# A change to a kernel

A Trainium2 kernel in Tile. Each change is traced through the code before it is run; then its result is given, and at the end why.

## The inputs

From the reference program:

~~~python
D_MODEL = 1024
BATCH = 1
SEQ = 512
DEPTH = 2
N_EVEN = (DEPTH + 1) // 2
N_ODD = DEPTH // 2
EPS = 1e-6
NEG_INF = -1e30
Q_BLOCK = 128
FOX_WIDTH = D_MODEL // 2
FOX_HEAD_DIM = 64
FOX_HEADS = FOX_WIDTH // FOX_HEAD_DIM
SC_WIDTH = D_MODEL - FOX_WIDTH
SC_GROUPS = SC_WIDTH // 64
SC_K = 3
AB_IN = 3 * FOX_WIDTH + FOX_HEADS + 3 * SC_WIDTH
LRU_WIDTH = D_MODEL
LRU_BW = 256
LRU_BLOCKS = LRU_WIDTH // LRU_BW
RG_CONV_K = 4
RG_C = 8.0
RG_MIN_RAD = 0.9
RG_MAX_RAD = 0.999
MEM_LEN = 256
MEM_HEADS = 4
MEM_HEAD_DIM = D_MODEL // MEM_HEADS
D_FF = ((8 * D_MODEL // 3 + 255) // 256) * 256
kernel_name = "fox_shortconv_rglru_sandwich_hybrid"
_drawn_inputs = setup_inputs
def setup_inputs(seed: int = 0) -> dict:
    key = jax.random.key(seed)
    ks = iter(jax.random.split(key, 40))
    dense = lambda shape, fan_in: jax.random.normal(next(ks), shape, jnp.float32) * (fan_in ** -0.5)
    gain = lambda shape: 1.0 + 0.02 * jax.random.normal(next(ks), shape, jnp.float32)
    small = lambda shape: 0.01 * jax.random.normal(next(ks), shape, jnp.float32)
    x = jax.random.normal(next(ks), (BATCH, SEQ, D_MODEL), jnp.float32)
    mem = jax.random.normal(next(ks), (BATCH, MEM_LEN, D_MODEL), jnp.float32)
    rad = jax.random.uniform(next(ks), (N_ODD, LRU_WIDTH), jnp.float32, RG_MIN_RAD, RG_MAX_RAD)
    c_lam = -jnp.log(jnp.expm1(-jnp.log(rad) / RG_C))
    return {
        "x": x,
        "mem": mem,
        "g_mix_pre": gain((DEPTH, D_MODEL)),
        "g_mix_post": gain((DEPTH, D_MODEL)),
        "g_cross_pre": gain((DEPTH, D_MODEL)),
        "g_mem": gain((DEPTH, D_MODEL)),
        "g_cross_post": gain((DEPTH, D_MODEL)),
        "g_ffn_pre": gain((DEPTH, D_MODEL)),
        "g_ffn_post": gain((DEPTH, D_MODEL)),
        "w_xq": dense((DEPTH, D_MODEL, D_MODEL), D_MODEL),
        "w_xkv": dense((DEPTH, D_MODEL, 2 * D_MODEL), D_MODEL),
        "w_xo": dense((DEPTH, D_MODEL, D_MODEL), D_MODEL),
        "w_ffn_gu": dense((DEPTH, D_MODEL, 2 * D_FF), D_MODEL),
        "w_ffn_down": dense((DEPTH, D_FF, D_MODEL), D_FF),
        "ab_w_in": dense((N_EVEN, D_MODEL, AB_IN), D_MODEL),
        "ab_b_f": jax.random.uniform(next(ks), (N_EVEN, FOX_HEADS), jnp.float32, 2.0, 5.0),
        "ab_conv_w": dense((N_EVEN, SC_K, SC_WIDTH), SC_K),
        "ab_w_out": dense((N_EVEN, D_MODEL, D_MODEL), D_MODEL),
        "c_w_in": dense((N_ODD, D_MODEL, 2 * LRU_WIDTH), D_MODEL),
        "c_conv_w": dense((N_ODD, RG_CONV_K, LRU_WIDTH), RG_CONV_K),
        "c_conv_b": small((N_ODD, LRU_WIDTH)),
        "c_w_a": dense((N_ODD, LRU_BLOCKS, LRU_BW, LRU_BW), LRU_BW),
        "c_b_a": small((N_ODD, LRU_BLOCKS, LRU_BW)),
        "c_w_i": dense((N_ODD, LRU_BLOCKS, LRU_BW, LRU_BW), LRU_BW),
        "c_b_i": small((N_ODD, LRU_BLOCKS, LRU_BW)),
        "c_lam": c_lam,
        "c_w_out": dense((N_ODD, LRU_WIDTH, D_MODEL), LRU_WIDTH),
    }
def setup_inputs(seed=0):
    import zlib
    import numpy as np
    out = dict(_drawn_inputs(seed))
    spreads = {}
    factors = {'g_mix_post': 2.845,
     'g_cross_pre': 3.239,
     'g_cross_post': 2.915,
     'g_ffn_pre': 2.957,
     'g_ffn_post': 4.167,
     'c_conv_b': 3.391,
     'c_b_a': 49.107,
     'c_b_i': 24.685}
    for name, (base, spread) in spreads.items():
        noise = np.random.default_rng([zlib.crc32(name.encode()), seed]).standard_normal(out[name].shape)
        drawn = base * np.exp(spread * noise) if base else spread * noise
        out[name] = __import__('jax').numpy.asarray(drawn.astype(out[name].dtype))
    for name, factor in factors.items():
        out[name] = (out[name] * factor).astype(out[name].dtype)
    return out
~~~

## The kernel

This version passes the check below. Parts that the changes do not touch are left out, as marked.

~~~python
from contextlib import ExitStack, nullcontext
import concourse.bass as bass
import concourse.tile as tile
from concourse import mybir
from concourse.masks import make_identity
from concourse._compat import with_exitstack
F32 = mybir.dt.float32
F32R = mybir.dt.float32r
BF16 = mybir.dt.bfloat16
AF = mybir.ActivationFunctionType
ALU = mybir.AluOpType
PE = mybir.EngineType.PE
P = 128
SEQ = 512
D = 1024
KT = D // P
NT = SEQ // P
MEM = 256
FF = 2816
NFF = FF // P
FOXW = 512
TAIL = 8
COPIES = 3
HOOKS = 0, 2
G = 14
SB = 8
GB = 6
WS = 4
MID = 3
WARM = 13
WARM2 = 4
WHI = 4
WLO = 4
EPS = 1e-6
GELU_C = 0.7978845608028654
RG_C = 8.0
@with_exitstack
def trunk_kernel(ctx: ExitStack, tc: tile.TileContext, a: dict, out: bass.AP):
    nc = tc.nc
    ctx.enter_context(tc.manual_schedule(engines={PE}))
    const = ctx.enter_context(tc.tile_pool(name="const", bufs=1))
    xpool = ctx.enter_context(tc.tile_pool(name="xpool", bufs=1))
    gpool = ctx.enter_context(tc.tile_pool(name="gpool", bufs=G))
    wst = ctx.enter_context(tc.tile_pool(name="wst", bufs=WS))
    wlo = ctx.enter_context(tc.tile_pool(name="wlo", bufs=WLO))
    whi = ctx.enter_context(tc.tile_pool(name="whi", bufs=WHI))
    gains = ctx.enter_context(tc.tile_pool(name="gains", bufs=GB))
    sp = ctx.enter_context(tc.tile_pool(name="sp", bufs=SB))
    tiny = ctx.enter_context(tc.tile_pool(name="tiny", bufs=20))
    psA = ctx.enter_context(tc.tile_pool(name="psA", bufs=4, space=bass.MemoryType.PSUM))
    psB = ctx.enter_context(tc.tile_pool(name="psB", bufs=4, space=bass.MemoryType.PSUM))
    dram = ctx.enter_context(tc.tile_pool(name="dram", bufs=1, space=bass.MemoryType.DRAM))
    def bankA():
        return psA.tile([P, 512], F32, tag="A", name="bA")
    def bankB():
        return psB.tile([P, 512], F32, tag="B", name="bB")
    def group(name):
        return gpool.tile([P, 4, 512], F32R, tag="g", name=name)
    def sbuf(name, n=512):
        return sp.tile([P, 516], F32, tag="s", name=name)[:, :n]
    def f(ap):
        return ap.bitcast(F32)
    ident = const.tile([P, P], F32, name="ident")
    make_identity(nc, ident)
    mask = const.tile([P, P], F32, name="mask")
# ... lines 66 to 70 left out
    junk = const.tile([P, 512], BF16, name="junk")
# ... lines 72 to 77 left out
    nhalf = const.tile([P, 1], F32, name="nhalf")
    nc.gpsimd.memset(nhalf, -0.5)
    x = [xpool.tile([P, D], F32, name=f"x{t}", tag=f"x{t}") for t in range(NT)]
    def load_x(t):
        nc.sync.dma_start(out=x[t], in_=a["x"][0, t * P:(t + 1) * P, :])
    def load_gain(ap, engine=nc.scalar):
        gs = []
        for hf in range(2):
            g = gains.tile([P, 512], F32, tag="gain", name="gain")
            engine.dma_start(out=g, in_=ap[hf * 512:(hf + 1) * 512].partition_broadcast(P))
            gs.append(g)
        return gs
    def split_w(st, nk, c):
        hi = whi.tile([P, nk, c], F32R, tag="wh", name="wh")
        lo = wlo.tile([P, nk, c], F32R, tag="wl", name="wl")
        split_out(st, hi, lo)
        return hi, lo
    def load_raw(w, k0, nk, c0, c):
        st = wst.tile([P, nk, c], F32, tag="st", name="st")
        pace(nc.sync.dma_start(
            out=st, in_=w.rearrange("(k p) n -> p k n", p=P)[:, k0:k0 + nk, c0:c0 + c]
        ))
        return st
    def load_w(w, k0, nk, c0, c):
        return split_w(load_raw(w, k0, nk, c0, c), nk, c)
    def load_rows(w, k0, n, c0):
        lo, hi = group("rl"), group("rh")
        for j in range(0, n, 2):
            js = slice(j, j + 2)
            split_out(load_raw(w, k0 + j, 2, c0, 512), hi[:, js, :], lo[:, js, :])
        return hi, lo
# ... lines 109 to 111 left out
    def pace(load):
        loads[0] += 1
        if loads[0] > 0 and loads[0] % (COPIES + 1) and copies:
            with tc.issue_after(load.ins):
                copies.pop(0)()
    def spend(n, behind=None):
        if behind is not None:
            pool[0] = nc.gpsimd.tensor_copy(out=stats("at")[:, 0:1], in_=behind).ins
        for _ in range(min(n, len(adds))):
            with tc.issue_after(pool[0]):
                pool[0] = adds.pop(0)().ins
# ... lines 123 to 136 left out
    bf = const.tile([8, 1], F32, name="bf")
    chan = const.tile([P, P], F32, name="chan")
    def ch(name, i, n=1):
        return chan[:, off[name] + i:off[name] + i + n]
    def log1p(e, w, s):
        nc.vector.tensor_scalar_add(out=w, in0=e, scalar1=2.0)
        nc.vector.reciprocal(out=w, in_=w)
# ... lines 144 to 154 left out
    lamc = const.tile([P, 8], F32, name="lamc")
    lamh = const.tile([P, 8], F32, name="lamh")
    hba = const.tile([P, 16], F32, name="hba")
# ... lines 158 to 163 left out
        ps = bankB()
# ... lines 165 to 177 left out
    def sumsq(src, acc):
        nc.scalar.activation(out=junk, in_=src, func=AF.Square, accum_out=acc)
    def rstd(st):
        nc.vector.tensor_scalar(
            out=st[:, 2:3], in0=st[:, 0:1], scalar1=1.0 / D, scalar2=EPS,
            op0=ALU.mult, op1=ALU.add,
        )
        nc.vector.scalar_tensor_tensor(
            out=st[:, 3:4], in0=st[:, 1:2], scalar=1.0 / D, in1=st[:, 2:3],
            op0=ALU.mult, op1=ALU.add,
        )
        pool[0] = nc.gpsimd.tensor_tensor(out=st[:, 4:5], in0=st[:, 3:4], in1=nhalf, op=ALU.pow).ins
        return st[:, 4:5]
    def stats(name):
        return tiny.tile([P, 8], F32, tag="st", name=name)
    def row_stats(xt, both=False):
        st = stats("pre")
        for hf in range(2):
            src = xt[:, hf * 512:(hf + 1) * 512]
            if both and hf:
                nc.vector.tensor_tensor_reduce(
                    out=sbuf("sq"), in0=src, in1=src, scale=1.0, scalar=0.0, op0=ALU.mult, op1=ALU.add,
                    accum_out=st[:, hf:hf + 1],
                )
            else:
                sumsq(src, st[:, hf:hf + 1])
        return rstd(st)
    def scaled(xt, g, r):
        hs = []
        for hf in range(2):
            h = sbuf("h")
            sl = slice(hf * 512, (hf + 1) * 512)
            nc.vector.scalar_tensor_tensor(
                out=h, in0=xt[:, sl], scalar=r, in1=g[hf], op0=ALU.mult, op1=ALU.mult
            )
            hs.append(h)
        return hs
    def prenorm(xt, g):
        return scaled(xt, g, row_stats(xt))
    class Feat:
        def __init__(self, hi, lo):
            self.hi, self.lo = hi, lo
    def new_hT():
        hi = [group("hTh") for _ in range(2)]
        lo = [group("hTl") for _ in range(2)]
        ft = Feat([hi[k // 4][:, k % 4, :] for k in range(KT)], [lo[k // 4][:, k % 4, :] for k in range(KT)])
        ft.ghi, ft.glo, ft.raw = hi, lo, None
        return ft
    def new_quads():
        ft = Feat(None, None)
        ft.quads = [[group("hTq") for _ in range(2)] for _ in range(2)]
        ft.raw = None
        return ft
    def dst_T(hT, hf, t):
        if hT.hi:
            sl = slice(t * P, (t + 1) * P)
            return hT.ghi[hf][:, :, sl], hT.glo[hf][:, :, sl]
        q, c = hT.quads[hf][t // 2], t % 2 * P
        return q[:, :, c:c + P], q[:, :, 256 + c:256 + c + P]
    def half_T(hT, k, half):
        if hT.hi:
            cols = slice(half * 256, half * 256 + 256)
            return hT.hi[k][:, cols], hT.lo[k][:, cols]
        q = hT.quads[k // 4][half][:, k % 4, :]
        return q[:, 0:256], q[:, 256:512]
    def put_T(hT, t, hs, bank=bankB, halves=(0, 1)):
        for hf in halves:
            ps = bank()
# ... lines 246 to 260 left out
        ps = bankB()
# ... lines 262 to 272 left out
    def mm3(ps, wh, wl, xh, xl, first, last):
        nc.tensor.matmul(out=ps, lhsT=wh, rhs=xh, start=first, stop=False)
        nc.tensor.matmul(out=ps, lhsT=wh, rhs=xl, start=False, stop=False)
        nc.tensor.matmul(out=ps, lhsT=wl, rhs=xh, start=False, stop=last)
    def w_chunk(w, c0):
        return [load_w(w, 4 * kh, 4, c0, 256) for kh in range(2)]
    def ws_steps(w, c0, hT, then):
        ws = w_chunk(w, c0)
        banks = [bankA() for _ in range(2)]
        for kh in range(2):
            wh, wl = ws[kh]
            for m, ps in enumerate(banks):
                for kk in range(4):
                    k = 4 * kh + kk
                    ms = slice(m * P, (m + 1) * P)
                    mm3(ps, wh[:, kk, ms], wl[:, kk, ms], hT.hi[k], hT.lo[k], k == 0, k == KT - 1)
                    yield 1
        then(banks)
    def ws_gemm(w, c0, hT):
        got = []
        for _ in ws_steps(w, c0, hT, got.extend):
            pass
        return got
# ... lines 296 to 298 left out
        def advance():
            nonlocal need, done, alive
            done = 0
            try:
                need = next(side)
            except StopIteration:
                alive = False
# ... lines 306 to 342 left out
    class Winograd:
        def __init__(self, hT):
            self.hT = hT
        def sums(self):
# ... lines 347 to 360 left out
            return steps
        def split_steps(self, src, to):
            return (lambda: nc.scalar.copy(out=to[0], in_=src),
                    lambda: nc.vector.tensor_tensor(out=to[1], in0=src, in1=f(to[0]), op=ALU.subtract))
        def load(self, w, c0):
            raw = f(group("wr")).rearrange("p a (b c) -> p (a b) c", c=256)
            rows = w.rearrange("(k p) n -> p k n", p=P)
            r = raw[:, 0:4, :], raw[:, 4:8, :]
            for kh in range(2):
                pace(nc.sync.dma_start(out=r[kh], in_=rows[:, 4 * kh:4 * kh + 4, c0:c0 + 256]))
            return r
        def prepare(self, r):
# ... lines 373 to 375 left out
            tt = wst.tile([P, 4, 256], F32, tag="st", name="tt")
            def parts_g():
                g = group("wg").rearrange("p a (b c) -> p (a b) c", c=256)
                return g[:, 0:4, :], g[:, 4:8, :]
            def parts_w(n):
                return (whi.tile([P, 4, n], F32R, tag="wh", name="wh"),
                        wlo.tile([P, 4, n], F32R, tag="wl", name="wl"))
# ... lines 383 to 395 left out
        def stream(self, chunks, extra, then, side):
# ... lines 397 to 410 left out
                def do(*names):
                    for s in names:
                        if s in steps:
                            steps[s]()
                def product(ps, a, b):
                    (hi, lo), (wt, ms) = self.parts[a], ws[b]
                    for k in range(4):
                        mm3(ps, wt[0][:, k, ms], wt[1][:, k, ms], hi[:, k, :], lo[:, k, :], k == 0, k == 3)
                    return ps
# ... lines 420 to 448 left out
            tail()
    def split_out(src, hi, lo, scale=None):
        if scale is None:
            nc.scalar.copy(out=hi, in_=src)
            nc.vector.tensor_tensor(out=lo, in0=src, in1=f(hi), op=ALU.subtract)
        else:
            nc.scalar.mul(out=hi, in_=src, mul=scale)
            nc.vector.scalar_tensor_tensor(
                out=lo, in0=src, scalar=scale, in1=f(hi), op0=ALU.mult, op1=ALU.subtract
            )
    class OutProj:
        def __init__(self, w, y, nk, g_post, g_pre, hT, first=bankA, second=bankB, final=False):
            self.w, self.y, self.nk = w, y, nk
            self.gains = g_post, g_pre
            self.hT, self.final = hT, final
            self.first, self.second = first, second
            self.banks = None
            self.tails = {}
            self.gate = None
            self.hs = [None] * NT
        def mm(self, ps, t, wt, kk, k, first, last):
            ts = slice(t * P, (t + 1) * P)
            wh, wl = wt
            yh, yl = self.y.hi[k][:, ts], self.y.lo[k][:, ts]
            nc.tensor.matmul(out=ps, lhsT=yh, rhs=wh[:, kk, :], start=first, stop=False)
            nc.tensor.matmul(out=ps, lhsT=yh, rhs=wl[:, kk, :], start=False, stop=False)
            nc.tensor.matmul(out=ps, lhsT=yl, rhs=wh[:, kk, :], start=False, stop=last)
# ... lines 476 to 495 left out
        def half0(self, ks, first, last):
            for _ in self.half0_steps(ks, first, last):
                pass
        def load_tail(self, k):
            self.tails[k] = load_rows(self.w, k, min(4, self.nk - k), 512)
# ... lines 501 to 538 left out
        def next(self, t, after=()):
            with ExitStack() as order:
                for ins in after:
                    order.enter_context(tc.issue_after(ins))
                self.hs[t] = prenorm(x[t], self.g_pre)
        def transpose(self, t, bank=bankB):
            return put_T(self.hT, t, self.hs[t], bank)
        def hook(self, m):
            if m == HOOKS[0]:
                self.next(NT - 1, self.transpose(2))
            elif m == HOOKS[1]:
                self.transpose(3)
    class DownProj(OutProj):
        NJ = NFF // 2
        NG = (NFF + 3) // 4
        ORDER = (("a11", "b11"), ("a22", "t4"), ("n3", "t3"), ("s2", "t2"), ("n1", "t1"), ("a12", "b21"), ("n4", "b22"))
        RAW = {"b11": (0, 0), "b12": (0, 1), "b21": (1, 0), "b22": (1, 1)}
        A = {"a21": 0, "n3": 0, "a11": 1, "n1": 1, "a22": 2, "s2": 2, "n4": 2, "a12": 3}
        SUMS = {"n3": ("a21", "a11"), "s2": ("a22", "n3"), "n1": ("a11", "s2"), "n4": ("a12", "s2")}
        GROUPS = 0, 1, 2, 4, 3, 5
        KEPT = 4
        def __init__(self, layer, g_post, g_pre, hT, final):
            super().__init__(a["w_ffn_down"][layer], None, NFF, g_post, g_pre, hT, final=final)
            self.sums = {n: dram.tile([self.NJ * P, 512], F32, name=f"{n}_{layer}") for n in ("t1", "t2", "t3", "t4")}
            self.y = dram.tile([P, self.NG, 4, 2, 256], F32, name=f"y_{layer}")
            self.raw, self.parts, self.st, self.wt, self.stg = {}, {}, {}, {}, {}
            self.items = [(pr, i) for pr in self.ORDER for i in self.GROUPS]
            self.follow = self.follow_w = None
            self.hs_ = {}
        def rows(self, name, j0, j1):
            if name in self.RAW:
                t, c = self.RAW[name]
                return self.w.rearrange("(j t p) n -> t p j n", t=2, p=P)[t][:, j0:j1, c * 512:c * 512 + 512]
            return self.sums[name].rearrange("(j p) n -> p j n", p=P)[:, j0:j1, :]
        def plan(self):
            for js in ((0, 2), (2, 4), (4, 6), (6, 8), (8, self.NJ)):
                for to, frm, add in (("t3", "b12", "b22"), ("t2", "b11", "t3"), ("t4", "b21", "t2"), ("t1", "b11", "b12")):
                    copies.append(lambda to=to, frm=frm, js=js: nc.sync.dma_start(
                        out=self.rows(to, *js), in_=self.rows(frm, *js)))
                    adds.append(lambda to=to, add=add, js=js: nc.gpsimd.dma_start(
                        out=self.rows(to, *js), in_=self.rows(add, *js), accum_op=ALU.add))
        def raw_group(self, i):
            if i not in self.raw:
                self.raw[i] = f(group("yb"))
            return self.raw[i]
        def y_rows(self, jp):
            if jp >= self.NJ - 2:
                j = jp % 2 * 256
                v = self.raw_group(jp // 2)[:, :, j:j + 256].rearrange("p (m h) c -> p m h c", h=2)
            else:
                v = self.stg[jp] = wst.tile([P, 2, 2, 256], F32, tag="st", name="yr")
            return [v[:, m] for m in range(2)]
        def put_y(self, jp):
            if jp in self.stg:
                pool[0] = nc.gpsimd.dma_start(out=self.y[:, jp // 2, :, jp % 2, :],
                                              in_=self.stg[jp].rearrange("p m h c -> p (m h) c")).ins
                if jp:
                    spend(1)
        def load_y(self, i):
            if i == (self.NJ - 2) // 2:
                nc.gpsimd.dma_start(out=self.raw_group(i)[:, :, 0:256], in_=self.y[:, i, :, 0, :])
            else:
                nc.gpsimd.dma_start(out=self.raw_group(i), in_=self.y[:, i].rearrange("p o j c -> p o (j c)"))
        def width(self, i):
            return 256 * min(2, self.NJ - 2 * i)
        def operand(self, name, i):
            return self.raw[i][:, self.A[name], 0:self.width(i)]
        def sub(self, o, n):
            x_, y_ = self.SUMS[o]
            i = self.GROUPS[n]
            nc.vector.tensor_tensor(
                out=self.operand(o, i), in0=self.operand(x_, i), in1=self.operand(y_, i), op=ALU.subtract)
        def a_parts(self, u):
            (name, _), i = self.items[u]
            if u % 2 == 0:
                self.parts[u // 2] = group("ya")
            g, n = self.parts[u // 2], self.width(i)
            return self.operand(name, i), g[:, u % 2 * 2, 0:n], g[:, u % 2 * 2 + 1, 0:n]
        def hi_a(self, u):
            src, hi, _ = self.a_parts(u)
            nc.scalar.copy(out=hi, in_=src)
            self.hs_[u] = src, hi
        def lo_a(self, u):
            g = self.parts[u // 2]
            src, hi = self.hs_[u]
            nc.vector.tensor_tensor(out=g[:, u % 2 * 2 + 1, 0:src.shape[-1]], in0=src, in1=f(hi), op=ALU.subtract)
        def load_b(self, s):
            (_, name), i = self.items[s]
            j0, j1 = 2 * i, min(2 * i + 2, self.NJ)
            self.st[s] = wst.tile([P, j1 - j0, 512], F32, tag="st", name="st")
            nc.sync.dma_start(out=self.st[s], in_=self.rows(name, j0, j1))
        def hi_b(self, s):
# ... lines 631 to 635 left out
            if keep >= 0:
                if keep % 2 == 0:
                    self.kept = group("rh"), group("rl")
                self.wt[s] = [g[:, keep % 2 * 2:keep % 2 * 2 + n, :] for g in self.kept]
            else:
                self.wt[s] = [pool.tile([P, n, 512], F32R, tag=tag, name=tag) for pool, tag in ((whi, "wh"), (wlo, "wl"))]
            nc.scalar.copy(out=self.wt[s][0], in_=self.st[s])
        def lo_b(self, s):
            if s < len(self.items):
                hi, lo = self.wt[s]
                nc.vector.tensor_tensor(out=lo, in0=self.st[s], in1=f(hi), op=ALU.subtract)
        def hi_f(self, n):
            w, c0s = self.follow_w
            if n == 0:
                self.follow = [[None, None] for _ in c0s]
            c, kh = n // 2, n % 2
            st = load_raw(w, 4 * kh, 4, c0s[c], 256)
            hi = whi.tile([P, 4, 256], F32R, tag="wh", name="wh")
            lo = wlo.tile([P, 4, 256], F32R, tag="wl", name="wl")
            self.follow[c][kh] = hi, lo
            self.fst = getattr(self, "fst", []) + [st]
            nc.scalar.copy(out=hi, in_=st)
        def lo_f(self, n):
            hi, lo = self.follow[n // 2][n % 2]
            nc.vector.tensor_tensor(out=lo, in0=self.fst[n], in1=f(hi), op=ALU.subtract)
        def mms(self, s, ts, banks):
            (_, _), i = self.items[s]
            wh, wl = self.wt[s]
# ... lines 664 to 666 left out
            for jj in range(n):
                for t in ts:
                    cs = slice(jj * 256 + t * P, jj * 256 + t * P + P)
                    yh, yl = g[:, s % 2 * 2, cs], g[:, s % 2 * 2 + 1, cs]
                    nc.tensor.matmul(out=banks[t], lhsT=yh, rhs=wh[:, jj, :], start=first and jj == 0, stop=False)
                    nc.tensor.matmul(out=banks[t], lhsT=yh, rhs=wl[:, jj, :], start=False, stop=False)
                    nc.tensor.matmul(out=banks[t], lhsT=yl, rhs=wh[:, jj, :], start=False, stop=last and jj == n - 1)
        def square(self, t, hf, src):
            if t not in self.sq:
                self.sq[t] = stats("post")
            sumsq(src, self.sq[t][:, hf:hf + 1])
        def gain(self, hf, c, to=None):
            nc.vector.tensor_tensor(out=c if to is None else to, in0=c, in1=self.g_post[hf], op=ALU.mult)
        def root(self, t):
            self.r[t] = rstd(self.sq[t])
        def first_half(self, t):
            st = self.sq[t]
            nc.vector.tensor_scalar(out=st[:, 2:3], in0=st[:, 0:1], scalar1=1.0 / D, scalar2=EPS, op0=ALU.mult, op1=ALU.add)
        def last_root(self, t):
            st = self.sq[t]
            nc.scalar.activation(out=st[:, 3:4], in_=st[:, 1:2], func=AF.Sqrt, scale=1.0 / D, bias=st[:, 2:3])
            nc.vector.reciprocal(out=st[:, 4:5], in_=st[:, 3:4])
            self.r[t] = st[:, 4:5]
        def add(self, t, c):
            r = self.r[t]
            for hf in range(2):
                xs = x[t][:, hf * 512:(hf + 1) * 512]
                nc.vector.scalar_tensor_tensor(out=xs, in0=c[hf], scalar=r, in1=xs, op0=ALU.mult, op1=ALU.add)
                if self.final:
                    engine = nc.gpsimd if t < 2 else nc.scalar if (t, hf) == (3, 1) else nc.sync
                    engine.dma_start(out=out[0, t * P:(t + 1) * P, hf * 512:(hf + 1) * 512], in_=xs)
        def square_x(self, t):
            self.sq[t] = stats("pre")
            for hf in range(2):
                sumsq(x[t][:, hf * 512:(hf + 1) * 512], self.sq[t][:, hf:hf + 1])
        def scale(self, t):
            self.hs[t] = scaled(x[t], self.g_pre, self.r[t])
        def scale_raw(self, t):
            self.hs[t] = [sbuf("h") for _ in range(2)]
            for hf, h in enumerate(self.hs[t]):
                nc.scalar.mul(out=h, in_=x[t][:, hf * 512:(hf + 1) * 512], mul=self.r[t])
        def run(self):
            N, M, KEPT = self.NG, len(self.items), self.KEPT
# ... lines 710 to 713 left out
            self.sq, self.r = {}, {}
            g1, g2 = f(group("c1")), f(group("c2"))
            p1, q, v, c21 = ([g[:, 2 * h + t, :] for t in range(2)] for g in (g1, g2) for h in range(2))
            bk = {}
            at = {g: [] for g in range(M + 1)}
            def do(g, *fns):
                at[g].extend(fns)
            made = 3
            for g in range(M):
                if g + 2 <= M - KEPT:
                    do(g, lambda g=g: self.lo_b(g + 2))
                if g + 3 <= M - KEPT:
                    do(g, lambda g=g: self.hi_b(g + 3))
                for u in range(made, min(made + (2 if g < 2 else 1), M)):
                    do(g, lambda u=u: self.lo_a(u))
                    if u + 1 < M:
# ... lines 730 to 734 left out
            for n, (g, h) in enumerate(((36, 36), (36, 37), (37, 37))):
                do(g, lambda n=n: self.hi_b(M - 3 + n))
                do(h, lambda n=n: self.lo_b(M - 3 + n))
            do(N, lambda: [nc.scalar.copy(out=p1[t], in_=bk[0][t]) for t in range(2)])
            do(4 * N, lambda: [tt(q[t], bk[3][t], p1[t], ALU.subtract) for t in range(2)])
            do(4 * N + 1, lambda: [tt(v[t], bk[2][t], q[t], ALU.add) for t in range(2)])
# ... lines 741 to 759 left out
            if not self.final:
                do(6 * N + 1, lambda: self.lo_f(1))
            banks_of = bankB, bankB, bankA, bankA, bankB, bankA, bankB
            for g in range(M - KEPT + 1):
                p = g // N
# ... lines 765 to 775 left out
            def total(t):
                tt(q[t], bk[6][t], q[t], ALU.add)
                self.square(2 + t, 1, q[t])
# ... lines 779 to 785 left out
            if not more:
                self.first_half(3)
                nc.scalar.activation(out=junk[:, 0:1], in_=self.sq[3][:, 2:3], func=AF.Sqrt)
            if more:
                self.pairs(2, 3)
# ... lines 791 to 809 left out
            if more:
                self.square_x(3)
                self.scale(2)
                self.root(3)
        def pairs(self, *js):
            for j in js:
                put_T_pair(self.hT, self.hs, j, "gp")
        def hook(self, m):
            if m == 2:
                put_T(self.hT, 2, self.hs[2], halves=(0,))
                self.scale(3)
                put_T(self.hT, 2, self.hs[2], halves=(1,))
            elif m == 3:
                put_T(self.hT, 3, self.hs[3], halves=(1,))
        def mid(self, m):
            if m == 3:
                put_T(self.hT, 3, self.hs[3], halves=(0,))
    memT = dram.tile([P, KT, MEM], F32, name="memT")
    def memory_rows():
        mg = group("mem")
        for t in range(2):
            st = stats("mem")
            mt = [f(mg)[:, 2 * t + hf, :] for hf in range(2)]
            for hf in range(2):
                nc.sync.dma_start(
                    out=mt[hf], in_=a["mem"][0, t * P:(t + 1) * P, hf * 512:(hf + 1) * 512]
                )
                sumsq(mt[hf], st[:, hf:hf + 1])
            r = rstd(st)
            for hf in range(2):
                nc.vector.tensor_scalar_mul(out=mt[hf], in0=mt[hf], scalar1=r)
        return mg
    def memory_T(layer, bank):
        raw = f(group("mTr")).rearrange("p a (b c) -> p (a b) c", c=MEM)
        vm = [group("mT") for _ in range(2)]
        vhl = [vm[k // 4][:, k % 4, :] for k in range(KT)]
        if layer:
            nc.sync.dma_start(out=raw, in_=memT)
        else:
            mg = memory_rows()
        def turn(t):
            for hf in range(2):
                ps = bank()
                for j in range(4):
                    nc.tensor.transpose(
                        out=ps[:, j * P:(j + 1) * P], in_=f(mg)[:, 2 * t + hf, j * P:(j + 1) * P], identity=ident
                    )
                nc.scalar.copy(out=raw[:, hf * 4:hf * 4 + 4, t * P:(t + 1) * P], in_=ps.rearrange("p (k c) -> p k c", k=4))
        def parts(ks):
            for k in ks:
                g = ch("gm", 8 * layer + k)
                hi, lo = vhl[k][:, 0:MEM], vhl[k][:, MEM:]
                nc.scalar.mul(out=hi, in_=raw[:, k, :], mul=g)
                nc.vector.scalar_tensor_tensor(
                    out=lo, in0=raw[:, k, :], scalar=g, in1=f(hi), op0=ALU.mult, op1=ALU.subtract
                )
        def last():
            turn(1)
            nc.gpsimd.dma_start(out=memT, in_=raw)
            parts(range(KT))
        if layer:
            return vhl, (lambda: parts(range(4)), lambda: parts(range(4, KT)))
        return vhl, (lambda: turn(0), last)
    def memory_kv(layer, vhl, between):
        w = a["w_xkv"][layer]
        kh_, kl_ = group("kh"), group("kl")
        kh = kh_.rearrange("p a (b c) -> p (a b) c", c=MEM)
        kl = kl_.rearrange("p a (b c) -> p (a b) c", c=MEM)
        for c in range(4):
            ws = w_chunk(w, c * 256)
            s = sbuf("ks")
            for m in range(2):
                ps = bankA()
                ms = slice(m * P, (m + 1) * P)
                for k in range(KT):
                    wh, wl = ws[k // 4]
                    nc.tensor.matmul(out=ps, lhsT=wh[:, k % 4, ms], rhs=vhl[k], start=k == 0, stop=False)
                    nc.tensor.matmul(out=ps[:, 0:MEM], lhsT=wl[:, k % 4, ms], rhs=vhl[k][:, 0:MEM], start=False, stop=k == KT - 1)
                sm = s[:, m * MEM:(m + 1) * MEM]
                nc.scalar.copy(out=sm, in_=ps[:, MEM:])
                nc.vector.tensor_tensor(out=sm, in0=ps[:, 0:MEM], in1=sm, op=ALU.add)
            split_out(s, kh_[:, c, :], kl_[:, c, :])
        between()
        vh, vl = group("vh"), group("vl")
        for nh in range(2):
            banks = [bankA() for _ in range(2)]
            for k2 in range(0, KT, 2):
                wh, wl = load_w(w, k2, 2, D + nh * 512, 512)
                for kk in range(2):
                    k = k2 + kk
                    for j in range(2):
                        ts = slice(j * P, (j + 1) * P)
                        mh, ml = vhl[k][:, 0:MEM][:, ts], vhl[k][:, MEM:][:, ts]
                        nc.tensor.matmul(out=banks[j], lhsT=mh, rhs=wh[:, kk, :], start=k == 0, stop=False)
                        nc.tensor.matmul(out=banks[j], lhsT=mh, rhs=wl[:, kk, :], start=False, stop=False)
                        nc.tensor.matmul(out=banks[j], lhsT=ml, rhs=wh[:, kk, :], start=False, stop=k == KT - 1)
            for j in range(2):
                split_out(banks[j], vh[:, 2 * j + nh, :], vl[:, 2 * j + nh, :])
        return kh, kl, vh, vl
    def cross(layer, hT, kv, proj, hTf):
        kh, kl, vh, vl = kv
        wq = a["w_xq"][layer]
        scale = -1.0 / 16.0
        o = Feat([None] * KT, [None] * KT)
        qs, ps_, pts = {}, {}, {}
        def q_head(h):
            banks = ws_gemm(wq, h * 256, hT)
            q = group("q")
            for m in range(2):
                split_out(banks[m], q[:, m, :], q[:, 2 + m, :], scale)
            qs[h] = q
            spend(3, f(q)[:, 3, 511:512])
        def scores(h):
            q = qs[h]
            pt = f(group("p")).rearrange("p a (b c) -> p (a b) c", c=MEM)
            for i2 in range(2):
                ps = bankB().rearrange("p (i c) -> p i c", c=MEM)
                for i in range(2):
                    ts = slice((2 * i2 + i) * P, (2 * i2 + i + 1) * P)
                    for m in range(2):
                        k = 2 * h + m
                        qh, ql = q[:, m, ts], q[:, 2 + m, ts]
                        nc.tensor.matmul(out=ps[:, i, :], lhsT=qh, rhs=kh[:, k, :], start=m == 0, stop=False)
                        nc.tensor.matmul(out=ps[:, i, :], lhsT=qh, rhs=kl[:, k, :], start=False, stop=False)
                        nc.tensor.matmul(out=ps[:, i, :], lhsT=ql, rhs=kh[:, k, :], start=False, stop=m == 1)
                st = stats("sm")
                nc.vector.tensor_reduce(out=st[:, 0:2], in_=ps, op=ALU.min, axis=mybir.AxisListType.X)
                for i in range(2):
                    pi = pt[:, 2 * i2 + i, :]
                    nc.scalar.activation(
                        out=pi, in_=ps[:, i, :], func=AF.Exp, scale=-1.0, bias=st[:, i:i + 1],
                        accum_out=st[:, 2 + i:3 + i],
                    )
                nc.vector.reciprocal(out=st[:, 4:6], in_=st[:, 2:4])
                for i in range(2):
                    pi = pt[:, 2 * i2 + i, :]
                    nc.vector.tensor_scalar_mul(out=pi, in0=pi, scalar1=st[:, 4 + i:5 + i])
            ps_[h] = pt
        def transposes(h):
            pT = group("pT")
            for j in range(2):
                ps = bankB()
                for i in range(NT):
                    nc.tensor.transpose(
                        out=ps[:, i * P:(i + 1) * P], in_=ps_[h][:, i, j * P:(j + 1) * P], identity=ident
                    )
                split_out(ps, pT[:, j, :], pT[:, 2 + j, :])
            pts[h] = pT
        def av(h):
            og = group("o")
            for m in range(2):
                ps = bankB()
                c0 = h * 256 + m * P
                for j in range(2):
                    cs = slice(c0 % 512, c0 % 512 + P)
                    mm3(ps, vh[:, 2 * j + c0 // 512, cs], vl[:, 2 * j + c0 // 512, cs],
                        pts[h][:, j, :], pts[h][:, 2 + j, :], j == 0, j == 1)
                split_out(ps, og[:, m, :], og[:, 2 + m, :])
                o.hi[2 * h + m], o.lo[2 * h + m] = og[:, m, :], og[:, 2 + m, :]
        q_head(0)
        q_head(1)
        scores(0)
        q_head(2)
        transposes(0)
        scores(1)
        av(0)
        q_head(3)
        transposes(1)
        scores(2)
        av(1)
        scores(3)
        proj.y = o
        transposes(2)
        proj.half0((0,), True, False)
        av(2)
        proj.half0((2,), False, False)
        transposes(3)
        proj.half0((4,), False, False)
        av(3)
        proj.half0((6,), False, True)
        hTf.raw = [f(group("raw")) for _ in range(2)]
        proj.half1()
    def ffn(layer, hT, prev, proj):
        w = a["w_ffn_gu"][layer]
        def act(jp, s, ub):
            ym = proj.y_rows(jp)
            for m in range(2):
                nc.vector.tensor_tensor(out=ym[m], in0=pair(s[m]), in1=pair(ub[m]), op=ALU.mult)
            proj.put_y(jp)
        def pair(ap):
            return ap.rearrange("p (h c) -> p h c", c=256)
        def chunks(jp):
            s, y_ = [], []
            def gate(m, sl, ps, sb, op):
                if not s:
                    s.extend(sbuf("sw") for _ in range(2))
                nc.vector.tensor_tensor(out=s[m][:, sl], in0=ps, in1=sb, op=op)
                if sl.start == 0:
                    nc.scalar.activation(out=s[m], in_=s[m], func=AF.Silu)
            def up(m, sl, ps, sb, op):
                if not y_:
                    y_.extend(proj.y_rows(jp))
                hs = slice(sl.start // 256, sl.stop // 256)
                nc.vector.tensor_tensor(out=y_[m][:, hs], in0=pair(ps), in1=pair(sb), op=op)
                mult = lambda: nc.vector.tensor_tensor(out=y_[m], in0=y_[m], in1=pair(s[m]), op=ALU.mult)
                if m == 1:
                    mult()
                    proj.put_y(jp)
                return mult if sl.start == 0 else None
            return [(w, jp * 256, bankB, gate), (w, FF + jp * 256, bankA, up)]
        def side(left):
            if left == 1:
                proj.load_y(0)
            if left:
                return {}
            for i in (1, 2, 4, 3):
                proj.load_y(i)
            return {"a": lambda: (proj.hi_b(0), proj.hi_a(0), proj.hi_b(1), proj.lo_b(0), proj.lo_a(0)),
                    "c": lambda: (proj.hi_a(1), proj.hi_b(2), proj.lo_b(1), proj.lo_a(1)),
                    "d": lambda: (proj.hi_a(2), proj.lo_a(2), proj.hi_a(3))}
        gb, ub = ws_gemm_split([w_chunk(w, c0) for c0 in (0, FF)], hT, prev.hook)
        with tc.manual_schedule(engines={mybir.EngineType.Activation, mybir.EngineType.DVE, mybir.EngineType.Pool}):
            first = [sbuf("sw") for _ in range(2)]
            silu = lambda m: lambda: nc.scalar.activation(out=first[m], in_=gb[m], func=AF.Silu)
            Winograd(hT).stream([c for jp in range(1, NFF // 2) for c in chunks(jp)],
                                {"act0": silu(0), "act1": silu(1)}, lambda: act(0, first, ub), side)
            proj.run()
    def fox(proj):
        w = a["ab_w_in"][0]
        H = 8
        hT = new_hT()
        vg = [group("v") for _ in range(2)]
        vhl = [vg[t // 2].rearrange("p a b -> p (a b)")[:, (t % 2) * 1024:(t % 2) * 1024 + 1024] for t in range(NT)]
        banks = [bankA() for _ in range(NT)]
        wv = {}
        warm = banks[NT - 1]
        def warm_up(n):
            for _ in range(n):
                nc.tensor.transpose(out=warm[:, 0:P], in_=ident, identity=ident)
        warm_up(WARM)
        passes = {t: 0 for t in range(NT)}
        def mm_v(k0, t, which="hxw"):
            ts = slice(t * P, (t + 1) * P)
            wh, wl = wv[k0]
            for c in which:
                for kk in range(2):
                    k = k0 + kk
                    passes[t] += 1
                    nc.tensor.matmul(
                        out=banks[t], lhsT=(hT.lo if c == "x" else hT.hi)[k][:, ts],
                        rhs=(wl if c == "w" else wh)[:, kk, :], start=passes[t] == 1, stop=passes[t] == 3 * KT
                    )
            if passes[t] == 3 * KT:
                dst = vhl[t].rearrange("p (m s d) -> p m s d", s=4, d=64)
                src = banks[t].rearrange("p (m s d) -> p m s d", s=2, d=64)
                split_out(src, dst[:, :, 0::3, :], dst[:, :, 1:3, :])
        with tc.manual_schedule(engines={PE, mybir.EngineType.Activation, mybir.EngineType.DVE}):
            load_x(0)
            for hf in range(2):
                nc.sync.dma_start(out=grow[32 * hf:32 * hf + 1], in_=a["g_mix_pre"][0:1, hf * 512:hf * 512 + 512])
            raw = {}
            for k0 in range(0, KT, 2):
                raw[k0] = load_raw(w, k0, 2, 2 * FOXW, 512)
                if k0 == 2:
# ... lines 1074 to 1076 left out
            def whi_v(k0):
                hi = whi.tile([P, 2, 512], F32R, tag="wh", name="wh")
                lo = wlo.tile([P, 2, 512], F32R, tag="wl", name="wl")
                wv[k0] = hi, lo
                nc.scalar.copy(out=hi, in_=raw[k0])
            def wlo_v(k0):
                nc.vector.tensor_tensor(out=wv[k0][1], in0=raw[k0], in1=f(wv[k0][0]), op=ALU.subtract)
            nc.scalar.activation(out=junk[:, 0:1], in_=nhalf, func=AF.Square)
            g = bankB(), bankB()
            for hf in range(2):
                nc.tensor.matmul(out=g[hf], lhsT=pick[:, hf * P:hf * P + P], rhs=grow, start=True, stop=True)
# ... lines 1088 to 1120 left out
            mm_v(6, 1)
            for k0 in range(0, KT - 2, 2):
                mm_v(k0, 2)
            put_T(hT, 3, hs)
            mm_v(KT - 2, 2)
            for k0 in range(0, KT, 2):
                mm_v(k0, 3)
        loads[0] = 0
        setup_chan()
        st = load_raw(w, 0, KT, 3 * FOXW, 32)
        wf = whi.tile([P, KT, 64], F32R, tag="wh", name="wf")
        split_out(st, wf[:, :, 0:32], wf[:, :, 32:64])
        ps = bankA()
        for k in range(KT):
            nc.tensor.matmul(out=ps[0:64], lhsT=wf[:, k, :], rhs=hT.hi[k], start=k == 0, stop=False)
            nc.tensor.matmul(out=ps[0:64], lhsT=wf[:, k, :], rhs=hT.lo[k], start=False, stop=k == KT - 1)
        z, e, t1, t2 = (sbuf(n)[0:H] for n in ("z", "e", "t1", "t2"))
        proj.gate = nc.scalar.copy(out=e, in_=ps[32:32 + H]).ins
        nc.vector.scalar_tensor_tensor(
            out=z, in0=ps[0:H], scalar=bf, in1=e, op0=ALU.add, op1=ALU.add
        )
        nc.scalar.activation(out=e, in_=z, func=AF.Abs)
        nc.scalar.activation(out=e, in_=e, func=AF.Exp, scale=-1.0)
        log1p(e, t1, t2)
        nc.vector.scalar_tensor_tensor(
            out=z, in0=z, scalar=0.0, in1=e, op0=ALU.min, op1=ALU.subtract
        )
        nc.vector.memset(t1, 1.0)
# ... lines 1149 to 1151 left out
        cum = dram.tile([H, SEQ], F32, name="cum")
        nc.gpsimd.dma_start(out=cum, in_=e)
        y = Feat([None] * KT, [None] * KT)
        yg, qk, cs = {}, {}, {}
        done = set()
        TO = [(0, 0), (1, 0), (2, 0), (1, 384)]
        def y_group(m):
            if m not in yg:
                yg[m] = group("y")
                y.hi[m], y.lo[m] = yg[m][:, 0, :], yg[m][:, 1, :]
                y.hi[4 + m], y.lo[4 + m] = yg[m][:, 2, :], yg[m][:, 3, :]
            return yg[m]
        def qk_pairs(m0):
            def put_q(banks):
                for i in range(2):
                    qk[m0 + i] = group("qk")
                    split_out(banks[i], qk[m0 + i][:, 0, :], qk[m0 + i][:, 1, :], -0.125)
            def put_k(banks):
                for i in range(2):
                    split_out(banks[i], qk[m0 + i][:, 2, :], qk[m0 + i][:, 3, :])
                    done.add(("qk", m0 + i))
            yield from ws_steps(w, m0 * P, hT, put_q)
            yield from ws_steps(w, FOXW + m0 * P, hT, put_k)
        def attention(m, ahead=0):
            g = qk[m]
            cb, ag = [], []
            for s in range(2):
                c = sbuf("cb")
                nc.gpsimd.dma_start(out=c, in_=cum[2 * m + s].partition_broadcast(P))
                cb.append(c)
                ag.append(group("pT"))
            pg, p1, gb = f(group("p")), sbuf("p1"), group("pT2")
            pt = [(pg[:, 2 * s, 384:512], p1[:, 256 * s:256 * s + 256], pg[:, 2 * s, 0:384], pg[:, 2 * s + 1, :])
                  for s in range(2)]
            yield ahead
            for blocks, steps in (((3, 2), 6), ((1, 0), 7)):
                bks = {}
                for i in blocks:
                    n = max(256, (i + 1) * P)
                    bks[i] = bk = [bankB(), bankB()]
                    ts = slice(i * P, (i + 1) * P)
                    for part, (qi, ki) in enumerate(((0, 2), (0, 3), (1, 2))):
                        for s in range(2):
                            rs = slice(64 * s, 64 * s + 64)
                            nc.tensor.matmul(out=bk[s][:, 0:n], lhsT=g[rs, qi, ts], rhs=g[rs, ki, 0:n],
                                             start=part == 0, stop=part == 2)
                for i in blocks:
# ... lines 1199 to 1248 left out
            def put_c(banks):
                for i in range(2):
                    cs[m0 + i] = sbuf("cs")
                    nc.scalar.copy(out=cs[m0 + i], in_=banks[i])
# ... lines 1253 to 1266 left out
            def put_b(banks):
                for i in range(2):
                    c = cs[m0 + i]
                    nc.vector.tensor_tensor(out=c, in0=c, in1=banks[i], op=ALU.mult)
                    gy = y_group(m0 + i)
                    split_out(c, gy[:, 2, :], gy[:, 3, :])
# ... lines 1273 to 1275 left out
        def main():
            yield from conv(0)
            yield from qk_pairs(2)
            yield from conv(2)
            yield from proj.half0_steps((4, 6), True, False)
            yield lambda: ("y", 1) in done
            yield from proj.half0_steps((0,), False, False)
            yield lambda: ("y", 3) in done
            yield from proj.half0_steps((2,), False, True)
        def side():
            yield 6
            for m in range(4):
                while ("qk", m) not in done:
                    yield 1
                yield from attention(m, 0 if m else 10)
        for _ in qk_pairs(0):
# ... lines 1292 to 1294 left out
    def rglru(hT, prev, proj):
        w = a["c_w_in"][0]
        U, PU, Q = {}, {}, {}
# ... lines 1298 to 1313 left out
        def gates(n):
            st = wst.tile([P, 4, 256], F32, tag="st", name="st")
# ... lines 1316 to 1391 left out
        def rest():
            for t in (2, 3):
                pm.transpose(t)
        kv = memory_kv(layer, vhl, rest)
# ... lines 1396 to 1402 left out
_INS = ['x', 'mem', 'g_mix_pre', 'g_mix_post', 'g_cross_pre', 'g_mem', 'g_cross_post', 'g_ffn_pre', 'g_ffn_post', 'w_xq', 'w_xkv', 'w_xo', 'w_ffn_gu', 'w_ffn_down', 'ab_w_in', 'ab_b_f', 'ab_conv_w', 'ab_w_out', 'c_w_in', 'c_conv_w', 'c_conv_b', 'c_w_a', 'c_b_a', 'c_w_i', 'c_b_i', 'c_lam', 'c_w_out']
def kernel(**inputs):
# ... lines 1405 to 1409 left out
    for name in _INS:
        v = _np.ascontiguousarray(inputs[name])
        arrays[f"in_{name}_dram"] = v
        args[name] = nc.dram_tensor(
            f"in_{name}_dram", v.shape, mybir.dt.from_np(v.dtype), kind="ExternalInput"
        ).ap()
    out = nc.dram_tensor("out_0_dram", (1, SEQ, D), F32, kind="ExternalOutput").ap()
# ... lines 1417 to 1421 left out
~~~

## The check

Each version is built for the chip and then run in the instruction-level simulator with its race detector on. The run must end, and the outputs must be finite and agree with the reference within bounds. A version can fail by a data race, a semaphore race, a deadlock, NaN or inf, wrong values, a read of memory that it has not written, or a refusal by the build. The simulator fills memory that was never written with NaN and refuses most reads of bytes that still belong to an earlier tile. Tile gives a tile its slot at its first write; tiles of one tag take their slots in the order in which the code first writes them, while other ready work may be reordered; a deadlock over slots is found when the kernel is built. The race detector takes semaphore waits and drains, with what follows from them, as order. Queue order serves between TensorE's matmuls and transposes, except in the row-tile case below; on another engine it does not order a compute instruction's write after an earlier compute instruction's read, whatever the distance. It also counts as data races, when nothing orders them, two engines on one PSUM bank and 32-partition quadrant, reads included; two matmuls from different row tiles of one tiling mode into one bank and quadrant; and two Pool instructions in which different Q7 cores both read or both write the same 16 partitions, the cores being counted from each operand's start partition. A wait on an engine's compute instruction covers its earlier compute instructions. Most reads of SBUF or PSUM bytes last written under another tensor's name are refused, padding included.

## Change 1, to the kernel above

~~~diff
--- before.py
+++ after.py
@@ -872,9 +872,8 @@
         return vhl, (lambda: turn(0), last)
     def memory_kv(layer, vhl, between):
         w = a["w_xkv"][layer]
-        kh_, kl_ = group("kh"), group("kl")
-        kh = kh_.rearrange("p a (b c) -> p (a b) c", c=MEM)
-        kl = kl_.rearrange("p a (b c) -> p (a b) c", c=MEM)
+        kg = [group("k") for _ in range(2)]
+        khl = [kg[k // 4][:, k % 4, :] for k in range(KT)]
         for c in range(4):
             ws = w_chunk(w, c * 256)
             s = sbuf("ks")
@@ -888,7 +887,8 @@
                 sm = s[:, m * MEM:(m + 1) * MEM]
                 nc.scalar.copy(out=sm, in_=ps[:, MEM:])
                 nc.vector.tensor_tensor(out=sm, in0=ps[:, 0:MEM], in1=sm, op=ALU.add)
-            split_out(s, kh_[:, c, :], kl_[:, c, :])
+            to = kg[c // 2][:, c % 2 * 2:c % 2 * 2 + 2, :]
+            split_out(s.rearrange("p (m c) -> p m c", c=MEM), to[:, :, 0:MEM], to[:, :, MEM:])
         between()
         vh, vl = group("vh"), group("vl")
         for nh in range(2):
@@ -905,9 +905,9 @@
                         nc.tensor.matmul(out=banks[j], lhsT=ml, rhs=wh[:, kk, :], start=False, stop=k == KT - 1)
             for j in range(2):
                 split_out(banks[j], vh[:, 2 * j + nh, :], vl[:, 2 * j + nh, :])
-        return kh, kl, vh, vl
+        return khl, vh, vl
     def cross(layer, hT, kv, proj, hTf):
-        kh, kl, vh, vl = kv
+        khl, vh, vl = kv
         wq = a["w_xq"][layer]
         scale = -1.0 / 16.0
         o = Feat([None] * KT, [None] * KT)
@@ -922,28 +922,25 @@
         def scores(h):
             q = qs[h]
             pt = f(group("p")).rearrange("p a (b c) -> p (a b) c", c=MEM)
-            for i2 in range(2):
-                ps = bankB().rearrange("p (i c) -> p i c", c=MEM)
-                for i in range(2):
-                    ts = slice((2 * i2 + i) * P, (2 * i2 + i + 1) * P)
-                    for m in range(2):
-                        k = 2 * h + m
-                        qh, ql = q[:, m, ts], q[:, 2 + m, ts]
-                        nc.tensor.matmul(out=ps[:, i, :], lhsT=qh, rhs=kh[:, k, :], start=m == 0, stop=False)
-                        nc.tensor.matmul(out=ps[:, i, :], lhsT=qh, rhs=kl[:, k, :], start=False, stop=False)
-                        nc.tensor.matmul(out=ps[:, i, :], lhsT=ql, rhs=kh[:, k, :], start=False, stop=m == 1)
+            for i in range(NT):
+                ps = bankB()
+                ts = slice(i * P, (i + 1) * P)
+                for m in range(2):
+                    k = 2 * h + m
+                    nc.tensor.matmul(out=ps, lhsT=q[:, m, ts], rhs=khl[k], start=m == 0, stop=False)
+                    nc.tensor.matmul(out=ps[:, 0:MEM], lhsT=q[:, 2 + m, ts], rhs=khl[k][:, 0:MEM], start=False, stop=m == 1)
                 st = stats("sm")
-                nc.vector.tensor_reduce(out=st[:, 0:2], in_=ps, op=ALU.min, axis=mybir.AxisListType.X)
-                for i in range(2):
-                    pi = pt[:, 2 * i2 + i, :]
-                    nc.scalar.activation(
-                        out=pi, in_=ps[:, i, :], func=AF.Exp, scale=-1.0, bias=st[:, i:i + 1],
-                        accum_out=st[:, 2 + i:3 + i],
-                    )
-                nc.vector.reciprocal(out=st[:, 4:6], in_=st[:, 2:4])
-                for i in range(2):
-                    pi = pt[:, 2 * i2 + i, :]
-                    nc.vector.tensor_scalar_mul(out=pi, in0=pi, scalar1=st[:, 4 + i:5 + i])
+                pi = pt[:, i, :]
+                nc.scalar.copy(out=pi, in_=ps[:, MEM:])
+                nc.vector.tensor_tensor_reduce(
+                    out=pi, in0=ps[:, 0:MEM], in1=pi, scale=1.0, scalar=3.0e38,
+                    op0=ALU.add, op1=ALU.min, accum_out=st[:, 0:1],
+                )
+                nc.scalar.activation(
+                    out=pi, in_=pi, func=AF.Exp, scale=-1.0, bias=st[:, 0:1], accum_out=st[:, 1:2],
+                )
+                nc.vector.reciprocal(out=st[:, 2:3], in_=st[:, 1:2])
+                nc.vector.tensor_scalar_mul(out=pi, in0=pi, scalar1=st[:, 2:3])
             ps_[h] = pt
         def transposes(h):
             pT = group("pT")
~~~

### Trace

1. The hunks, in order.
   - `memory_kv` setup: `kh_`, `kl_` (two gpool tiles, tag "g") become `kg`, two tiles of the same tag and shape [P,4,512] F32R. `khl[k]` is a 512-column view.
   - `memory_kv` store: `split_out` now takes a [P,2,256] view of `s` and writes hi into columns 0:256 and lo into 256:512 of two rows of `kg[c // 2]`.
   - The return and the unpacking go from four values to three.
   - `scores`: four `bankB()` tiles instead of two and four `stats("sm")` instead of two. Two matmuls per m replace three. An ACT copy and a `tensor_tensor_reduce` with add/min are added, and exp runs in place.

2. Does the K index agree between writer and reader? In chunk c, `sm` for m holds channel block 2c+m, 256 memory columns.
   - c=0: `kg[0][:, 0:2, :]`, blocks 0 and 1. `khl[0]` is `kg[0][:, 0, :]` and `khl[1]` is `kg[0][:, 1, :]`.
   - c=1: `kg[0][:, 2:4, :]`, read as `khl[2]`, `khl[3]`.
   - c=3: `c // 2` = 1, `c % 2 * 2` = 2, so `kg[1][:, 2:4, :]`, blocks 6 and 7. `khl[6]` is `kg[1][:, 2, :]`.
   
   In `scores(h)`, k = 2h+m runs from 0 to 7. All eight 512-column rows are filled, hi and lo, before cross reads them. The names match, since the views are of the same tiles.

3. Are the shapes in `split_out` consistent? `s` is `sbuf("ks")`, [:, :512] of a 516-column tile. Splitting its last dim gives [P,2,256] with steps 256 and 1. `to[:, :, 0:MEM]` is [P,2,256] with steps 512 and 1. The ACT copy writes F32R, then DVE subtracts `f(hi)` of the same shape and writes F32R. Every later dim stays inside the tile's 2048-element row, so no partition is crossed. All operands are in SBUF and start at partition 0.

4. Do the group slots change order or pressure? Before, both tiles were first written at c=0. Now `kg[0]` is first written at c=0 and `kg[1]` at c=2. Inside the c loop the printed code writes no other "g" tile: `w_chunk` uses st/wh/wl, and `s` uses sp. `between()` and `vh, vl` come after c=3. The tag order stays k, k, vh, vl. `kg[1]` occupies its slot later, and `kg[0]` has its last reader in `scores(1)`, earlier than before. Pressure falls; there is no new cycle.

5. What does the bank hold? For one i, matmul 1 (m=0, start=True) writes all 512 columns: qh·kh | qh·kl. It clears the bank's bits and sets every column's bit. Matmul 2 adds ql·kh to columns 0:256. m=1 adds qh·[kh|kl] with start=False, where the bits are set, then ql·kh with stop=True. Left half plus right half is qh·kh + ql·kh + qh·kl over both m, the same three products as before.

   Is there harm in columns 256:512 having no stop=True? The Trainium skill's PSUM page says `last_mm` has no observable effect on hardware. For the simulator, `memory_kv` has this exact flag sequence, full-width stop=False then half-width stop=k==KT-1, followed by the same two reads of `ps[:, MEM:]` and `ps[:, 0:MEM]`. That is the same accumulation layout with two terms instead of eight. The output is 512 fp32 columns = 2048 bytes, one bank. The F32R moving operand of 512 columns is within the limit.

6. Can two engines meet in the bank? ACT `copy(out=pi, in_=ps[:, MEM:])` reads it; DVE then reads `ps[:, 0:MEM]`. DVE's `in1=pi` depends on the ACT copy's output, so its wait follows the ACT read's completion. PE's matmuls precede both through the RAW dependency on `ps`. The next user of the slot waits for the tile's release, which depends on all accessors. The order is closed on every pair.

7. Is `tensor_tensor_reduce` legal here? It has one PSUM input (`in0`) and one SBUF input (`in1`), and the skill allows one tensor input from PSUM per VectorE instruction. The output is SBUF fp32. `out` equals `in1` element for element, so an elementwise stream reads each location before writing it; as a two-input op it has no 2-port split that could overtake the reads. `row_stats` already uses the builder with `scale=1.0, scalar=0.0, op0=ALU.mult, op1=ALU.add, accum_out=...`, so `scalar` serves as the seed of the reduction. Here the seed is 3.0e38, finite in fp32 (maximum about 3.4e38) and above any score, so min gives the row minimum. `min` as op1 is used nowhere else in the printed code; the Trainium skill does not say which ops the accumulator admits. That remains a small uncertainty.

8. Do the values come out right? q was split with scale -1/16, so pi holds -logit. st[:, 0:1] = min(pi) = -max(logit). Exp computes exp(-pi + min) = exp(logit - max), at most 1. `accum_out=st[:, 1:2]` sums 256 terms including a 1, so the reciprocal at st[:, 2:3] is finite. Each i has its own `st`, and columns 0, 1 and 2 are each written before they are read. `pi` = `pt[:, i, :]` for i=0..3 covers the four query blocks, matching `ps_[h][:, i, ...]` in `transposes`.

9. Hazards on `pi`: ACT copy writes, DVE reads and writes, ACT exp reads and writes, DVE multiplies. Each step consumes the previous step's result across engines. The multiply's write after DVE's earlier read is ordered through exp, which waited for the reduce and on which the multiply waits. `reciprocal` reads st[:, 1:2] from ACT, and the multiply reads `reciprocal`'s result, a dependency that Tile tracks and waits for.

10. Can bankB or "st" slots deadlock? PE goes in code order. `scores` takes four bankB tiles in turn, and each is freed by its own copy and reduce, neither of which needs later PE work. When `scores(3)` runs, `proj.half0` has not begun, and the default `first` is bankA. After it, `transposes` and `av` take bankB as before. Of 20 "st" slots a call now takes four, each ending with its own multiply. `spend` adds an "at" tile that is released after the copy that writes it. Code order is feasible for DVE and ACT, which are not under manual schedule in cross.

11. Other users of the tuple: the printed unpacking is in `cross` alone, and it matches `return khl, vh, vl`. Lines 1396 to 1402 are left out; they carry `kv` somewhere, and nothing is assumed of them.

12. Weighing: no printed line leads to a fault. The riskiest new access is the in-place `tensor_tensor_reduce` reading `ps[:, 0:MEM]` next to ACT's read of the same bank. It is closed by `in1=pi`, which makes it wait for that ACT copy. The residue is the min reduction's treatment by the builder. The forecast is that the version should pass.

Verdict before the run: it passes the check (chance of passing: 87 in 100).

### Result

The version passed the check. It also gave the right result on a Trainium2 chip.

## Why change 1 passed

A near version was refused by the build:

~~~text
AssertionError: custom_op TENSOR_TENSOR_REDUCE_ADD_MIN: in0 and in1 are both PSUM; copy one to SBUF first
  line 1414, in kernel: trunk_kernel(tc, args, out)
  line 1394, in trunk_kernel: cross(layer, hTc, kv, pc, hTf)
  line 967, in cross: scores(0)
  line 934, in scores: nc.vector.tensor_tensor_reduce(
~~~

From that version to this one:

~~~diff
--- before.py
+++ after.py
@@ -932,6 +932,7 @@
                 st = stats("sm")
                 pi = pt[:, i, :]
+                nc.scalar.copy(out=pi, in_=ps[:, MEM:])
                 nc.vector.tensor_tensor_reduce(
-                    out=pi, in0=ps[:, 0:MEM], in1=ps[:, MEM:], scale=1.0, scalar=3.0e38,
+                    out=pi, in0=ps[:, 0:MEM], in1=pi, scale=1.0, scalar=3.0e38,
                     op0=ALU.add, op1=ALU.min, accum_out=st[:, 0:1],
                 )
~~~

The easiest break is in `scores`. One bank now holds both halves of a score block: the matmul with `rhs=khl[k]` fills 512 columns, and the `ql` matmul adds into `ps[:, 0:MEM]`. The halves still have to be summed. The near version gave the reduce `in0=ps[:, 0:MEM], in1=ps[:, MEM:]`, and the build refused it: "in0 and in1 are both PSUM; copy one to SBUF first". The rule comes from the message. The Trainium skill's PSUM page agrees, allowing a VectorE instruction at most one tensor input from PSUM and stating that on trn2 a second one reads as zeros with no error.

The passing version first runs `nc.scalar.copy(out=pi, in_=ps[:, MEM:])` and then takes `in1=pi`. That leaves one PSUM input. It also makes the reduce depend on the copy, so ACT's read and DVE's read of the same bank are ordered.

The layout holds as well. Chunk c writes rows `c % 2 * 2` and the next of `kg[c // 2]`, which are `khl[2c]` and `khl[2c+1]`; `scores(h)` reads `khl[2 * h + m]`. The left half sums qh·kh and ql·kh and the right half holds qh·kl, so the earlier three products remain.

The trace in hindsight. The forecast was right. Step 7 decided it: it counted one PSUM and one SBUF input for `tensor_tensor_reduce`, the count on which the near version was refused. Step 6 adds the bank order through `in1=pi`, and steps 2 and 5 the indices and the products. The result settles step 7's open doubt over min as `op1`: the message names a built form, TENSOR_TENSOR_REDUCE_ADD_MIN, and the passing version ran with it in the simulator and on the chip. It also settles step 5's question about columns 256:512 without a `stop=True`. Step 10 leans on the default `first=bankA`, though the construction of `pc` is not printed; step 11 notes only that lines 1396 to 1402, which use `kv`, are left out.

To carry over. When a change splits a matmul result into two halves of one PSUM bank and adds them on VectorE, count the tensor inputs that lie in PSUM: one half has to reach SBUF first. Check also that the copy feeds the add, so that the two engines' reads of the bank are ordered.
